# A change to a kernel

A Trainium2 kernel in Tile for eight cores. Each change is traced through the code before it is run; then its result is given, and at the end why.

## The inputs

From the reference program:

~~~python
D_MODEL = 1024
BATCH = 1
SEQ = 512
DEPTH = 1
HEAD_DIM = 64
A_HEADS = 8
A_WIDTH = A_HEADS * HEAD_DIM
DECAY_LORA = 64
ICLR_LORA = 64
GATE_LORA = 160
GN_EPS = 64e-5
B_HEADS = 8
B_WIDTH = B_HEADS * HEAD_DIM
MOBA_BLOCK = 256
MOBA_TOP_K = 3
MOBA_Q_CHUNK = 16
FFN_HIDDEN = ((8 * D_MODEL // 3 + 255) // 256) * 256
RMS_EPS = 1e-6
SHIFT_WIDTH = 3 * A_WIDTH + DECAY_LORA + ICLR_LORA + GATE_LORA
PROJ_WIDTH = SHIFT_WIDTH + 3 * B_WIDTH + 2 * D_MODEL
kernel_name = "hybrid_rwkv7_moba_gated_block"
_drawn_inputs = setup_float32
def setup_float32(seed: int = 0) -> dict:
    key = jax.random.key(0)
    ks = jax.random.split(key, 22)
    L = DEPTH
    f32 = jnp.float32
    def nrm(k, shape, scale):
        return jax.random.normal(k, shape, f32) * scale
    return {
        "x": nrm(ks[0], (BATCH, SEQ, D_MODEL), 1.0),
        "norm_mix_g": 1.0 + nrm(ks[1], (L, D_MODEL), 0.02),
        "w_in": nrm(ks[2], (L, D_MODEL, PROJ_WIDTH), D_MODEL ** -0.5),
        "mu_shift": jax.random.uniform(ks[3], (L, SHIFT_WIDTH), f32),
        "w0": jax.random.uniform(ks[4], (L, A_WIDTH), f32, -6.0, 0.0),
        "w_decay_up": nrm(ks[5], (L, DECAY_LORA, A_WIDTH), 0.5 * DECAY_LORA ** -0.5),
        "a0": nrm(ks[6], (L, A_WIDTH), 0.5),
        "w_iclr_up": nrm(ks[7], (L, ICLR_LORA, A_WIDTH), ICLR_LORA ** -0.5),
        "w_gate_up": nrm(ks[8], (L, GATE_LORA, A_WIDTH), GATE_LORA ** -0.5),
        "k_k": 0.85 + nrm(ks[9], (L, A_WIDTH), 0.05),
        "k_a": 1.0 + nrm(ks[10], (L, A_WIDTH), 0.05),
        "r_k": nrm(ks[11], (L, A_HEADS, HEAD_DIM), 0.1),
        "ln_x_w": 1.0 + nrm(ks[12], (L, A_WIDTH), 0.02),
        "ln_x_b": nrm(ks[13], (L, A_WIDTH), 0.02),
        "w_up_a": nrm(ks[14], (L, A_WIDTH, D_MODEL), A_WIDTH ** -0.5),
        "w_up_b": nrm(ks[15], (L, B_WIDTH, D_MODEL), B_WIDTH ** -0.5),
        "w_o": nrm(ks[16], (L, D_MODEL, D_MODEL), D_MODEL ** -0.5),
        "norm_ffn_g": 1.0 + nrm(ks[17], (L, D_MODEL), 0.02),
        "w_ffn_in": nrm(ks[18], (L, D_MODEL, 2 * FFN_HIDDEN), D_MODEL ** -0.5),
        "w_ffn_out": nrm(ks[19], (L, FFN_HIDDEN, D_MODEL), FFN_HIDDEN ** -0.5),
        "norm_final_g": 1.0 + nrm(ks[20], (D_MODEL,), 0.02),
    }
def setup_float32(seed=0):
    import zlib
    import numpy as np
    out = dict(_drawn_inputs(seed))
    spreads = {}
    factors = {'norm_mix_g': 3.801,
     'w_decay_up': 7.212,
     'k_k': 27.079,
     'k_a': 3.041,
     'ln_x_w': 61.998,
     'ln_x_b': 59.278,
     'norm_ffn_g': 11.659,
     'norm_final_g': 8.763}
    for name, (base, spread) in spreads.items():
        noise = np.random.default_rng([zlib.crc32(name.encode()), seed]).standard_normal(out[name].shape)
        drawn = base * np.exp(spread * noise) if base else spread * noise
        out[name] = __import__('jax').numpy.asarray(drawn.astype(out[name].dtype))
    for name, factor in factors.items():
        out[name] = (out[name] * factor).astype(out[name].dtype)
    return out
def setup_inputs():
    return {k: jnp.asarray(v).astype(jnp.bfloat16) for k, v in setup_float32(0).items()}
~~~

## The kernel

This version passes the check below. Parts that the changes do not touch are left out, as marked.

~~~python
import contextlib
import ml_dtypes
import numpy as np
import concourse.bass as bass
from concourse import mybir
BF = mybir.dt.bfloat16
F = mybir.dt.float32
ALU = mybir.AluOpType
ACT = mybir.ActivationFunctionType
KAPPA = 0.5 * float(np.exp(-0.5))
GROUPS = [list(range(8))]
def input_shard_spec():
    eight = ("core_a", "core_b", "hbm")
    spec = {"x": (None, eight, None), "w_ffn_out": (None, eight, None), "r_k": (None, eight, None)}
    for n in ("w0", "a0", "k_k", "k_a", "ln_x_w", "ln_x_b"):
        spec[n] = (None, eight)
    for n in ("w_decay_up", "w_iclr_up"):
        spec[n] = (None, None, eight)
    return spec
def _consts():
    p = np.arange(128)
    c = {}
    c["ident"] = np.eye(128)
    same = (p[:, None] // 64) == (p[None, :] // 64)
    s, t = p[:, None], p[None, :]
    l21 = same & (s % 64 < 32) & (t % 64 >= 32)
    tt, ss = p[:, None] % 32, np.arange(32)[None, :]
    lv = []
    for b in (1, 2, 4, 8, 16):
        lv.append((tt // (2 * b) == ss // (2 * b)) & (tt % (2 * b) >= b) & (ss % (2 * b) < b))
    lev1T = (tt // 2 == ss // 2) & (ss % 2 >= 1) & (tt % 2 < 1)
    c["lev01"] = np.concatenate([lv[0], lev1T], 1)
    c["lev"] = np.concatenate(lv[1:], 1)
    c["i32"] = tt == ss
    c["mMD"] = np.concatenate([same & (s < t), same & (s <= t)], 1)
    c["mLE"] = np.concatenate([l21, same & (s <= t)], 1)
    c["neg_qk"] = np.where(p[None, :] > p[:, None], -1e20, 0.0)
    c["neg_kq"] = np.where(p[:, None] > p[None, :], -1e20, 0.0)
    sm = np.zeros((128, 2, 32))
    for k in range(2):
        for q in range(128):
            sm[q, k, k * 16 + q % 16] = 1.0
    c["sumM"] = sm.reshape(128, 64)
    c["pair"] = (p[:, None] % 32 == p[None, :] % 32) & same
    cols, off = {}, 0
    for k, v in c.items():
        cols[k] = (off, v.shape[1])
        off += v.shape[1]
    arr = np.concatenate([np.asarray(v, np.float32) for v in c.values()], 1).astype(ml_dtypes.bfloat16)
    return arr, cols
def kernel(tc, ins, outs):
    nc = tc.nc
    out = outs[0]
    pid = nc.sync.partition_id()
    with contextlib.ExitStack() as st:
        sb = st.enter_context(tc.sbuf_pool(name="sb", bufs=1))
        pp = st.enter_context(tc.psum_pool(name="pp", bufs=1))
        cnt = [0]
        def S(shape, dt=BF, name=None, tag=None, bufs=1):
            cnt[0] += 1
            nm = f"{name or 's'}_{cnt[0]}"
            return sb.tile(shape, dt, name=nm, tag=tag or nm, bufs=bufs)
        BUFS = {"pj": 3, "ch": 4, "tp": 1}
        def PM(tag, shape=(128, 512), dt=F):
            cnt[0] += 1
            return pp.tile(list(shape), dt, name=f"{tag}_{cnt[0]}", tag=tag, bufs=BUFS[tag])
        sync, act, dve, pe, pool = nc.sync, nc.scalar, nc.vector, nc.tensor, nc.gpsimd
        mm = pe.matmul
        def load(dst, src, **kw):
            sync.dma_start(out=dst, in_=src, **kw)
        def colv(ap):
            return ap.rearrange("(p o) -> p o", o=1)
        xt = S([64, 1024], name="xt")
# ... lines 74 to 78 left out
        def C(k):
            o, n = ccol[k]
            return cst[:, o : o + n]
# ... lines 82 to 86 left out
        def cols(base, n=64):
            return w_in[:, :, bass.ds(pid * n + base, n)]
        wl = S([128, 8, 128], name="wl")
        load(wl[:], w_in[:, :, 1536:1664])
        wkr = S([128, 8, 128], name="wkr")
        load(wkr[:, :, 0:64], cols(512))
        load(wkr[:, :, 64:128], cols(0))
        prm = S([128, 12], name="prm")
        prf = S([128, 12], F, name="prf")
        pool.memset(prm[:], 0.0)
        mu = ins["mu_shift"][0]
# ... lines 98 to 103 left out
        load(wda[64:128], ins["w_iclr_up"][0])
        man = tc.manual_schedule(engines={mybir.EngineType.PE, mybir.EngineType.Activation, mybir.EngineType.DVE, mybir.EngineType.Pool})
        man.__enter__()
        dz = S([128, 512], name="dz")
        dve.memset(dz[:, 0:256], 0.0)
        pool.memset(dz[:, 256:512], 0.0)
        wm = PM("pj")
        def warm(n, cols_=512):
            for _ in range(n):
                mm(wm[:, 0:cols_], dz[:, 0:128], dz[:, 0:cols_], start=True, stop=True)
        warm(7)
        halfneg = S([128, 4], F, name="halfneg")
        pool.memset(halfneg[:], -0.5)
        identf = S([128, 128], F, name="identf")
        pool.tensor_copy(identf[:], ident)
        onec = S([128, 1], name="onec")
        pool.memset(onec[:], 1.0)
        junk = S([64, 2, 512], BF, name="junk")
        ss1 = S([64, 2], F, name="ss1")
        act.activation(junk[:, 0, :], xt[:, 0:512], ACT.Square, scale=1.0 / 32, accum_out=ss1[:, 0:1])
        dve.scalar_tensor_tensor(junk[:, 1, :], xt[:, 512:1024], 1.0 / 1024, xt[:, 512:1024], ALU.mult, ALU.mult, accum_out=ss1[:, 1:2])
        ptx = PM("tp", (128, 8, 64), BF)
        for k in range(8):
            pe.transpose(ptx[:, k, :], xt[:, 128 * k : 128 * k + 128], ident[0:64, 0:64])
        ms1 = S([64, 1], F, name="ms1")
        dve.scalar_tensor_tensor(ms1[:], ss1[:, 1:2], 1e-6, ss1[:, 0:1], ALU.add, ALU.add)
        rs1 = S([64, 1], F, name="rs1")
        pool.tensor_tensor(rs1[:], ms1[:], halfneg[0:64, 0:1], ALU.pow)
        xg = S([128, 8, 64], F, name="xg")
        dve.tensor_tensor(xg[:], ptx[:], g1[:].unsqueeze(2).to_broadcast([128, 8, 64]), ALU.mult)
        xoT = S([128, 8, 64], name="xoT")
        act.copy(xoT[:], ptx[:])
        pbc = PM("ch", (128, 64))
        mm(pbc[:], rs1[:].to_broadcast([64, 128]), identf[0:64, 0:64])
        hTo = S([128, 8, 64], name="hTo")
        dve.tensor_tensor(hTo[:], xg[:], pbc[:].unsqueeze(1).to_broadcast([128, 8, 64]), ALU.mult)
        warm(17)
        hT = S([128, 9, 512], name="hT", tag="hT")
        def exchange(dst, src, **pat):
            with tc.collective(replica_groups=GROUPS, shared_outs=[dst], sems=1) as cc:
                (recv,) = cc.sems
                inc = cc.remote_dma_broadcast_einops(dst, src, remote_sem=recv, **pat)
                cc.wait_inc(recv, inc, acquire=[dst])
        exchange(hT[:, 1:9], hTo[:].rearrange("p k t -> p (k t)"), repeat="R p f -> S p R f")
        hTv = hT[:, 1:9].rearrange("p r (k t) -> p k r t", t=64)
        scr = S([1, 8], name="scr")
        dve.memset(hT[:, 0, :], 0.0)
        load(scr[:], hTo[0:1, 0, 0:8])
        wvv = S([128, 8, 128], name="wvv")
        wqk = S([128, 8, 128], name="wqk")
        load(wvv[:, :, 0:64], cols(1024))
        load(wvv[:, :, 64:128], cols(2848))
        lo = ccol["neg_qk"][0]
        load(cst[:, 128:lo], cdram[:, 128:lo])
        load(wqk[:, :, 0:64], cols(1824))
        load(wqk[:, :, 64:128], cols(2336))
        load(cst[:, lo:], cdram[:, lo:])
        pos = np.arange(512)
        al = np.zeros((8, 2, 512), np.float32)
        for h in range(8):
            al[h, 0] = (pos % 256) * 2.0 ** -(h + 1)
            al[h, 1] = (pos // 256) * 256 * 2.0 ** -(h + 1)
        aldram = nc.inline_tensor(al.astype(ml_dtypes.bfloat16), name="alibi")
        KA = S([128, 512], name="KA")
        QA = S([128, 512], name="QA")
        pool.memset(KA[64:128, :], 0.0)
        pool.memset(KA[64:65, :], 1.0)
        pool.memset(QA[64:128, :], 0.0)
        pool.memset(QA[96:98, :], 1.0)
        load(KA[96:98, :], aldram[bass.ds(pid, 1)].rearrange("o r t -> (o r) t"))
        rkc = S([64, 1], name="rkc")
        load(rkc[:], colv(ins["r_k"][0].flatten()))
        lnw = S([128, 64], name="lnw")
        lnb = S([128, 64], name="lnb")
        load(lnw[:], ins["ln_x_w"][0].partition_broadcast(128))
        load(lnb[:], ins["ln_x_b"][0].partition_broadcast(128))
        wgd = S([128, 8, 160], name="wgd")
        load(wgd[:], w_in[:, :, 1664:1824])
        mugd = S([128, 2], name="mugd")
        pool.memset(mugd[:], 0.0)
        load(mugd[:, 0:1], colv(mu[1664:1792]))
        load(mugd[0:32, 1:2], colv(mu[1792:1824]))
        wgu = S([128, 512], name="wgu")
        wgu2 = S([32, 512], name="wgu2")
        load(wgu[:], ins["w_gate_up"][0][0:128])
        load(wgu2[:], ins["w_gate_up"][0][128:160])
# ... lines 190 to 192 left out
        hpv = S([128, 8], name="hpv")
        load(hpv[:], hT[:, bass.ds(pid, 1), :].rearrange("p o (k t) -> p (o k) t", t=64)[:, :, 63], allow_slow_non_contiguous=True)
        wup = S([128, 8, 1024], name="wup", tag="wup")
        for r in range(0, 8, 2):
# ... lines 197 to 204 left out
        for k in range(0, 8, 4):
            for j in range(2):
                load(wfi[:, k : k + 4, j, :], w_fi[:, k : k + 4, bass.ds(pid * 352 + 2816 * j, 352)])
        wfo = S([128, 3, 1024], name="wfo")
        load(wfo[:, 0:2, :], ins["w_ffn_out"][0][0:256].rearrange("(k p) c -> p k c", p=128))
        load(wfo[0:96, 2, :], ins["w_ffn_out"][0][256:352])
        gf = S([128, 512], name="gf")
        for p_ in range(2):
            for h in range(2):
                o = 64 * p_ + 32 * h
                load(gf[o : o + 32, :], ins["norm_final_g"][512 * h : 512 * h + 512].partition_broadcast(32))
        dve.tensor_copy(prf[:], prm[:])
        dve.tensor_copy(prf[64:128, 3:6], prf[0:64, 3:6])
        dve.tensor_copy(prf[64:128, 1:2], prf[0:64, 0:1])
        om = S([128, 12], F, name="om")
        dve.tensor_scalar(om[:], prf[:], -1.0, 1.0, ALU.mult, ALU.add)
        hb = S([128, 2], F, name="hb")
        dve.tensor_scalar(hb[:], prf[:, 3:5], 0.5, None, ALU.mult)
        c21 = S([128, 2], F, name="c21")
        dve.tensor_scalar(c21[0:64, 0:1], prf[0:64, 6:7], 0.5, None, ALU.mult)
        dve.tensor_scalar(c21[0:64, 1:2], prf[0:64, 6:7], -0.5, 1.0, ALU.mult, ALU.add)
        pool.memset(c21[64:128, :], -0.5)
        rmask = S([128, 512], BF, name="rmask")
        pool.memset(rmask[:], 1.0)
        pool.memset(rmask[:].rearrange("p (c t) -> p c t", t=64)[:, :, 0:1], 0.0)
        man.__exit__(None, None, None)
        def proj(ps, w, lohi=(0, 512)):
            r0, r1 = lohi[0] // 64, lohi[1] // 64
            for k in range(8):
                mm(ps[:].rearrange("p (r t) -> p r t", t=64), w[:, k, :], hTv[:, k, r0:r1], start=k == 0, stop=k == 7)
        HS = [(0, 0, 256), (1, 256, 512)]
        H_ = lambda shape, dt, nm: [S(shape, dt, name=nm) for _ in range(2)]
        def shift(o, pss_, j, n, sc_tag):
            t = S([128, 256], F, name="tsh", tag=sc_tag, bufs=2)
            act.activation(t[:], pss_[n][:], ACT.Copy, scale=om[:, j : j + 1])
            dve.scalar_tensor_tensor(o[n][:, 1:256], pss_[n][:, 0:255], prf[:, j : j + 1], t[:, 1:256], ALU.mult, ALU.add)
            if n == 0:
                pool.tensor_copy(o[0][:, 0:1], t[:, 0:1])
            else:
                dve.scalar_tensor_tensor(o[1][:, 0:1], pss_[0][:, 255:256], prf[:, j : j + 1], t[:, 0:1], ALU.mult, ALU.add)
        wa, kr, vv = H_([128, 256], BF, "wa"), H_([128, 256], BF, "kr"), H_([128, 256], BF, "vv")
        psw, psk = [], []
        for n, l, h in HS:
            psw.append(PM("pj", (128, 256)))
            proj(psw[n], wl, (l, h))
        for n, l, h in HS:
            psk.append(PM("pj", (128, 256)))
            proj(psk[n], wkr, (l, h))
        twd, thw, tha = H_([64, 256], BF, "twd"), H_([128, 256], F, "thw"), H_([128, 256], BF, "tha")
        cs, kkf, sq = H_([128, 256], F, "cs"), H_([128, 256], BF, "kkf"), H_([64, 256], BF, "sq")
        fac, kb, IP = H_([128, 256], BF, "fac"), H_([128, 256], BF, "kb"), H_([128, 256], BF, "IP")
        kn, KB, KBh = H_([128, 256], BF, "kn"), H_([128, 256], BF, "KB"), H_([128, 256], BF, "KBh")
        ssb, inv = H_([128, 2], F, "ssb"), H_([128, 2], F, "inv")
        AR = H_([128, 2, 2, 128], BF, "AR")
        Pt = H_([128, 4, 65], BF, "Pt")
        DG = H_([64, 4, 64], BF, "DG")
        for n in range(2):
            pool.memset(Pt[n][:, :, 0:1], 1.0)
        pwa = []
        for n, l, h in HS:
            shift(wa, psw, 8, n, "sht")
            act.activation(twd[n][:], wa[n][0:64, :], ACT.Tanh)
            pwa.append([PM("ch", (128, 256)) for _ in range(2)])
            for j, (lw, rh) in enumerate(((wda[0:64], twd[n][:]), (wda[64:128], wa[n][64:128, :]))):
                for o in (0, 64):
                    mm(pwa[n][j][o : o + 64, :], lw, rh, start=True, stop=True, skip_group_check=True)
            shift(kr, psk, 1, n, "sht2")
            act.activation(thw[n][:], pwa[n][0][:], ACT.Tanh, scale=0.5, bias=hb[:, 0:1])
            dve.tensor_scalar(kkf[n][0:64], kr[n][0:64], prf[0:64, 5:6], None, ALU.mult)
            dve.tensor_tensor(sq[n][:], kkf[n][0:64], kkf[n][0:64], ALU.mult)
            pss = PM("ch", (128, 2))
            for i in range(2):
                mm(pss[:, i : i + 1], sq[n][:, 128 * i : 128 * i + 128], onec[0:64, :], start=i == 0, stop=True, skip_group_check=True)
            dve.tensor_scalar(ssb[n][:], pss[:], 1e-24, None, ALU.max)
            pool.tensor_tensor(inv[n][:], ssb[n][:], halfneg[:, 0:2], ALU.pow)
            dve.tensor_scalar(thw[n][:], thw[n][:], 1.0, None, ALU.add)
            dve.tensor_tensor_scan(cs[n][:], rmask[:, 0:256], thw[n][:], 0.0, ALU.mult, ALU.add)
            act.activation(tha[n][:], pwa[n][1][:], ACT.Tanh, scale=0.5, bias=hb[:, 1:2])
            act.activation(kkf[n][64:128], kr[n][0:64], ACT.Copy, scale=prf[0:64, 5:6])
            pool.tensor_scalar(fac[n][:], tha[n][:], c21[:, 0:1], c21[:, 1:2], ALU.mult, ALU.add)
            act.activation(Pt[n][:, :, 1:65], cs[n][:].rearrange("p (c t) -> p c t", t=64), ACT.Exp, scale=-KAPPA)
            act.activation(IP[n][:], cs[n][:], ACT.Exp, scale=KAPPA)
            pbk = PM("ch", (128, 256))
            for i in range(2):
                mm(pbk[:, 128 * i : 128 * i + 128], inv[n][:, i : i + 1].to_broadcast([128, 128]), identf[:], start=i == 0, stop=True, skip_group_check=True)
            dve.tensor_tensor(kn[n][:], pbk[:], kkf[n][:], ALU.mult)
            c4 = lambda ap: ap.rearrange("p (c t) -> p c t", t=64)
            i4v = lambda ap: ap.rearrange("p (i c t) -> p i c t", i=2, c=2)
            AR5 = AR[n][:].rearrange("p i a (c t) -> p i a c t", c=2)
            P4 = Pt[n][:].rearrange("p (i c) t -> p i c t", c=2)
            dve.tensor_tensor(AR5[:, :, 0], i4v(kn[n][:]), P4[:, :, :, 0:64], ALU.mult)
            dve.tensor_tensor(kb[n][64:128], kn[n][64:128], fac[n][64:128], ALU.mult)
            dve.tensor_tensor(KB[n][64:128], kb[n][64:128], IP[n][64:128], ALU.mult)
        c4 = lambda ap: ap.rearrange("p (c t) -> p c t", t=64)
        i4v = lambda ap: ap.rearrange("p (i c t) -> p i c t", i=2, c=2)
        L01, Lb, XX = [None] * 2, [None] * 2, [None] * 2
        MD, LE = H_([128, 2, 2, 128], BF, "MD"), H_([128, 2, 2, 128], BF, "LE")
        G, KBt, Vt = H_([128, 2, 128], BF, "G"), H_([128, 2, 128], BF, "KBt"), H_([128, 2, 64], BF, "Vt")
        VB = H_([128, 2, 65], BF, "VB")
        for n in range(2):
            pool.memset(VB[n][:, :, 64:65], 1.0)
        lev = C("lev").rearrange("p (b s) -> p b s", b=4)
        mk = lambda k: C(k).unsqueeze(1).to_broadcast([128, 2, 256])
        def lmat(n):
            pL = PM("ch", (128, 2, 2, 32))
            for a in range(2):
                for i in range(2):
                    for q in range(4):
                        ts = slice(32 * q, 32 * q + 32)
                        tok = slice(128 * i + 32 * q, 128 * i + 32 * q + 32)
                        x_, y_ = AR[n][64:128, i, 0, ts], KB[n][64:128, tok]
                        mm(pL[ts, a, i, :], x_ if a == 0 else y_, y_ if a == 0 else x_, start=(i == 0 and a == 0), stop=True, skip_group_check=True)
            L01[n] = S([128, 2, 2, 32], name="L01")
            dve.tensor_tensor(L01[n][:], pL[:], C("lev01").rearrange("p (a s) -> p a s", a=2).unsqueeze(2).to_broadcast([128, 2, 2, 32]), ALU.mult)
            XX[n] = S([128, 2, 2, 32], name="XX")
            dve.tensor_tensor(XX[n][:].rearrange("p a i s -> p (a i) s"), L01[n][:].rearrange("p a i s -> p (a i) s"), C("i32").unsqueeze(1).to_broadcast([128, 4, 32]), ALU.add)
            Lb[n] = S([128, 4, 2, 32], name="Lb")
            dve.tensor_tensor(Lb[n][:], pL[:, 0].unsqueeze(1).to_broadcast([128, 4, 2, 32]), lev.unsqueeze(2).to_broadcast([128, 4, 2, 32]), ALU.mult)
        def level(n, b):
            pW = PM("ch", (128, 2, 32))
            for i in range(2):
                for q in range(4):
                    ts = slice(32 * q, 32 * q + 32)
                    mm(pW[ts, i, :], Lb[n][ts, b, i, :], XX[n][ts, 1, i, :], start=i == 0, stop=True, tile_position=(32 * q, 32 * q), skip_group_check=True)
            WT = S([128, 2, 32], name="WT")
            act.copy(WT[:], pW[:])
            pX = PM("ch", (128, 2, 2, 32))
            for i in range(2):
                for q in range(4):
                    ts = slice(32 * q, 32 * q + 32)
                    mm(pX[ts, 0, i, :], WT[ts, i, :], XX[n][ts, 0, i, :], start=i == 0, stop=True, tile_position=(32 * q, 32 * q), skip_group_check=True)
                    mm(pX[ts, 1, i, :], XX[n][ts, 0, i, :], WT[ts, i, :], start=False, stop=True, tile_position=(32 * q, 32 * q), skip_group_check=True)
            XN = S([128, 2, 2, 32], name="XN")
            dve.tensor_tensor(XN[:], pX[:], XX[n][:], ALU.add)
            XX[n] = XN
        def mats(n, hp):
            p_ = PM("ch", (128, 2, 256))
            for i in range(2):
                mm(p_[:, i, :], KB[n][hp : hp + 64, 128 * i : 128 * i + 128], AR[n][hp : hp + 64, i].rearrange("p a t -> p (a t)"), start=i == 0, stop=True, skip_group_check=True)
            dst, m = (MD, "mMD") if hp == 0 else (LE, "mLE")
            dve.tensor_tensor(dst[n][:].rearrange("p i a t -> p i (a t)"), p_[:], mk(m), ALU.mult)
        def aT_(n):
            p_ = PM("tp", (128, 2, 64), BF)
            for i in range(2):
                pe.transpose(p_[:, i, :], AR[n][0:64, i, 0, :], ident[0:64, 0:64])
            act.copy(G[n][:, :, 0:64], p_[:])
        def kbT_(n):
            p_ = PM("tp", (128, 2, 128), BF)
            for i in range(2):
                pe.transpose(p_[:, i, :], KBh[n][:, 128 * i : 128 * i + 128], ident)
            act.copy(KBt[n][:], p_[:])
        def vT_(n):
            p_ = PM("tp", (128, 2, 128), BF)
            for i in range(2):
                pe.transpose(p_[:, i, :], vv[n][:, 128 * i : 128 * i + 128], ident)
            act.copy(Vt[n][:], p_[:, :, 0:64])
            act.copy(VB[n][:, :, 0:64], p_[:, :, 64:128])
        def mv_(n):
            p_ = PM("ch", (128, 2, 64))
            for i in range(2):
                mm(p_[:, i, :], MD[n][:, i, 0, :], Vt[n][:, i, :], start=i == 0, stop=True, skip_group_check=True)
            act.copy(G[n][:, :, 64:128], p_[:])
        def scaled(n):
            AR5 = AR[n][:].rearrange("p i a (c t) -> p i a c t", c=2)
            P4 = Pt[n][:].rearrange("p (i c) t -> p i c t", c=2)
            pool.tensor_tensor(kb[n][0:64], kr[n][0:64], fac[n][0:64], ALU.mult)
            dve.tensor_tensor(KB[n][0:64], kb[n][0:64], IP[n][0:64], ALU.mult)
            for hp in (0, 64):
                dve.tensor_tensor(AR5[hp : hp + 64, :, 1], i4v(kr[n][64:128, :]), P4[64:128, :, :, 1:65], ALU.mult)
            pool.tensor_tensor(c4(KBh[n][:]), c4(KB[n][:]), Pt[n][:, :, 64:65].to_broadcast([128, 4, 64]), ALU.mult)
            pool.tensor_tensor(DG[n][:], ident[0:64, 0:64].unsqueeze(1).to_broadcast([64, 4, 64]), Pt[n][0:64, :, 64:65].to_broadcast([64, 4, 64]), ALU.mult)
        psv = []
        for n in range(2):
            lmat(n)
        for n, l, h in HS:
            psv.append(PM("pj", (128, 256)))
            proj(psv[n], wvv, (l, h))
        for n in range(2):
            level(n, 0)
        for n in range(2):
            scaled(n)
            mats(n, 0)
        for n in range(2):
            level(n, 1)
        for n in range(2):
            shift(vv, psv, 2, n, "sht")
            vT_(n)
            aT_(n)
        for n in range(2):
            level(n, 2)
        for n in range(2):
            mv_(n)
# ... lines 397 to 400 left out
        def applyX(n, rhs):
            pz = PM("ch", (128, 2, 128))
            for i in range(2):
                for q in range(4):
                    ts = slice(32 * q, 32 * q + 32)
                    mm(pz[ts, i, :], XX[n][ts, 1, i, :], rhs[ts, i, :], start=i == 0, stop=True, tile_position=(32 * q, 32 * q), skip_group_check=True)
            return pz
        Z0, G2, Z = H_([128, 2, 128], BF, "Z0"), H_([128, 2, 128], BF, "G2"), H_([128, 2, 128], BF, "Z")
        FT, H, GT = H_([64, 2, 2, 64], BF, "FT"), H_([64, 2, 2, 64], F, "H"), H_([64, 2, 128], BF, "GT")
        pY = [None] * 2
        def solve(n):
            pz = applyX(n, G[n])
            act.copy(Z0[n][:], pz[:])
            pg = PM("ch", (128, 2, 128))
            for i in range(2):
                mm(pg[:, i, :], LE[n][:, i, 0, :], Z0[n][:, i, :], start=i == 0, stop=True, skip_group_check=True)
            dve.tensor_tensor(G2[n][:], pg[:], G[n][:], ALU.add)
            pz = applyX(n, G2[n])
            act.copy(Z[n][:], pz[:])
# ... lines 420 to 440 left out
        add = S([128, 4, 64], name="add")
        def step(c):
            n, i, h = c // 4, (c // 2) % 2, c % 2
            pS = PM("ch", (64, 64))
            mm(pS[:], FT[n][:, i, h, :], Sb[:, c, :])
            dve.tensor_tensor(Sb[:, c + 1, :], pS[:], H[n][:, i, h, :], ALU.add)
        def ybase(n):
            pGT = PM("ch", (64, 2, 128))
            for i in range(2):
                mm(pGT[:, i, :], Z[n][:, i, 0:64], LE[n][:, i, 1, :], start=i == 0, stop=True, skip_group_check=True)
            dve.tensor_tensor(GT[n][:], pGT[:], AR[n][0:64, :, 1, :], ALU.add)
            pY[n] = PM("ch", (128, 2, 64))
            for i in range(2):
                mm(pY[n][:, i, :], LE[n][:, i, 1, :], Z[n][:, i, 64:128], start=i == 0, stop=False, skip_group_check=True)
                mm(pY[n][:, i, :], MD[n][:, i, 1, :], Vt[n][:, i, :], start=False, stop=False, skip_group_check=True)
        def ychunk(c):
            n, i, h = c // 4, (c // 2) % 2, c % 2
            rs = slice(64 * h, 64 * h + 64)
            mm(pY[n][rs, i, :], GT[n][:, i, rs], Sb[:, c, :], start=False, stop=True, skip_group_check=True)
        def stats(i):
            py = pY[i // 2][:, i % 2, :]
            dve.bn_stats(st6[:, i, :], py)
            dve.bn_aggr(mv[:, i, :], st6[:, i, :])
            dve.tensor_scalar(ve[:, i : i + 1], mv[:, i, 1:2], 64e-5, None, ALU.add)
            pool.tensor_tensor(rsd[:, i : i + 1], ve[:, i : i + 1], halfneg[:, 0:1], ALU.pow)
            dve.scalar_tensor_tensor(yc[:, i, :], py, mv[:, i, 0:1], lnw[:], ALU.subtract, ALU.mult)
        def yout(i):
            dve.scalar_tensor_tensor(yab[:, i, 0:64], yc[:, i, :], rsd[:, i : i + 1], add[:, i, :], ALU.mult, ALU.add)
        def ytr(i):
            pty = PM("tp", (128, 128), BF)
            pe.transpose(pty[:], yab[:, i, :], ident)
            act.copy(yT[:, 128 * i : 128 * i + 128], pty[:])
# ... lines 473 to 475 left out
        def bonus(n):
            pool.tensor_copy(rk[n][:], kr[n][64:128, :])
            pool.tensor_tensor(rk[n][:], rk[n][:], kb[n][0:64], ALU.mult)
            pbn = PM("ch", (128, 2))
            for i in range(2):
                mm(pbn[:, i : i + 1], rk[n][:, 128 * i : 128 * i + 128], rkc[:], start=i == 0, stop=True, skip_group_check=True)
            act.copy(bon[:, 2 * n : 2 * n + 2], pbn[:])
            nn = slice(2 * n, 2 * n + 2)
            pool.tensor_tensor(tmpb[:, nn], Vt[n][:], bon[:, nn].unsqueeze(2).to_broadcast([128, 2, 64]), ALU.mult)
            pool.tensor_tensor(add[:, nn], tmpb[:, nn], lnb[:].unsqueeze(1).to_broadcast([128, 2, 64]), ALU.add)
# ... lines 486 to 509 left out
        stats(2)
        ychunk(6)
        ychunk(7)
        stats(3)
        yout(2)
        yout(3)
        psq = PM("pj")
        proj(psq, wqk)
        act.activation(QA[0:64, :], psq[0:64, :], ACT.Copy, scale=0.125)
        act.copy(KA[0:64, :], psq[64:128, :])
        mx = S([128, 4], F, name="mx")
        mxb = S([128, 4], name="mxb")
        QB = S([128, 512], name="QB")
        for i in range(4):
            n = 128 * (i + 1)
            pq = PM("pj", (128, n))
            mm(pq[:], QA[0:98, 128 * i : n], KA[0:98, 0:n], start=True, stop=False)
            mm(pq[:, 128 * i : n], ident, C("neg_qk"), start=False, stop=True)
            dve.tensor_reduce(mx[:, i : i + 1], pq[:], mybir.AxisListType.X, ALU.max)
        pool.tensor_scalar(mxb[:], mx[:], -1.0, None, ALU.mult)
        pool.tensor_copy(QB[:], QA[:])
        pmr = PM("pj")
        for i in range(4):
            mm(pmr[64:65, 128 * i : 128 * i + 128], mxb[:, i : i + 1], ident, start=i == 0, stop=True, skip_group_check=True)
        act.copy(QB[64:65, :], pmr[64:65, :])
        pex = []
        po_ = None
        for j in range(4):
            n = 512 - 128 * j
            pk = PM("pj", (128, n))
            mm(pk[:], KA[0:98, 128 * j : 128 * j + 128], QB[0:98, 128 * j : 512], start=True, stop=False)
            mm(pk[:, 0:128], ident, C("neg_kq"), start=False, stop=True)
            pex.append(S([128, n], name="pexp"))
            act.activation(pex[j][:], pk[:], ACT.Exp)
        po_ = PM("pj", (128, 4, 65))
# ... lines 545 to 633 left out
        TG = ("pj", "ch", "pj", "ch", "pj", "ch")
        aT = []
        for m in range(3):
            n = sizes[m]
            pgu = []
            for j in range(2):
                p_ = PM(TG[2 * m + j], (n, 512))
                for k in range(8):
                    mm(p_[:].rearrange("p (r t) -> p r t", t=64), wfi[:, k, j, 128 * m : 128 * m + n], hFv[:, k], start=k == 0, stop=k == 7)
                pgu.append(p_)
            th = S([n, 512], name="th", tag="th", bufs=2)
            act.activation(th[:], pgu[0][:], ACT.Tanh, scale=0.5)
            t1 = S([n, 512], F, name="t1", tag="t1", bufs=2)
            dve.scalar_tensor_tensor(t1[:], th[:], 1.0, pgu[0][:], ALU.add, ALU.mult)
            a_ = S([n, 4, 8, 16], name="aT")
            v3 = lambda ap: ap.rearrange("p (s t a) -> p s t a", s=8, t=4)
            dve.tensor_tensor(a_[:].rearrange("p t s a -> p s t a"), v3(t1[:]), v3(pgu[1][:]), ALU.mult)
            aT.append(a_)
        x1 = S([128, 512], F, name="x1")
        pxr = PM("tp")
        for dt in range(8):
            for p_ in range(2):
                o = 64 * p_ + 32 * (dt // 4)
                mm(pxr[o : o + 32, 128 * (dt % 4) : 128 * (dt % 4) + 128], x1T[:, dt, 32 * p_ : 32 * p_ + 32], identf[:], start=dt % 4 == 0, stop=True, tile_position=(0, o), skip_group_check=True)
        act.copy(x1[:], pxr[:])
        sumM = C("sumM").rearrange("p (t m) -> p t m", t=2)
        pairf = S([128, 128], F, name="pairf")
        pool.tensor_copy(pairf[:], C("pair"))
        par = [S([128, 2, 1024], name="par") for _ in range(2)]
        rc = [S([128, 2, 1024], name="rc") for _ in range(2)]
        x2 = S([128, 512], F, name="x2")
        jk = S([128, 512], name="jk")
        ssq = S([128, 1], F, name="ssq")
        msq = S([128, 1], F, name="msq")
# ... lines 668 to 671 left out
        def ffn_out(p_):
            e = 0
            for tt in range(2):
                t = 2 * p_ + tt
                for h in range(2):
                    po_ = PM(TG[(2 * t + h) % 6])
                    for m in range(3):
                        n = sizes[m]
                        mm(po_[:], aT[m][:, t].rearrange("p s a -> p (s a)"), wfo[0:n, m, 512 * h : 512 * h + 512], start=m == 0, stop=m == 2)
                    dst = par[p_][:, tt, 512 * h : 512 * h + 512]
                    if e % 2 == 0:
                        act.activation(dst, po_[:], ACT.Copy, scale=0.5)
                    else:
                        dve.tensor_scalar(dst, po_[:], 0.5, None, ALU.mult)
                    e += 1
        def final(p_):
# ... lines 688 to 710 left out
~~~

## The check

Each version is built for the chip and then run in the instruction-level simulator with its race detector on. The run must end, and the outputs must be finite and agree with the reference within bounds. A version can fail by a data race, a semaphore race, a deadlock, NaN or inf, wrong values, a read of memory that it has not written, or a refusal by the build. The simulator fills memory that was never written with NaN and refuses most reads of bytes that still belong to an earlier tile. Tile gives a tile its slot at its first write; tiles of one tag take their slots in the order in which the code first writes them, while other ready work may be reordered; a deadlock over slots is found when the kernel is built.

## Change 1, to the kernel above

~~~diff
--- before.py
+++ after.py
@@ -41,7 +41,6 @@
         for q in range(128):
             sm[q, k, k * 16 + q % 16] = 1.0
     c["sumM"] = sm.reshape(128, 64)
-    c["pair"] = (p[:, None] % 32 == p[None, :] % 32) & same
     cols, off = {}, 0
     for k, v in c.items():
         cols[k] = (off, v.shape[1])
@@ -114,6 +113,26 @@
         warm(7)
         halfneg = S([128, 4], F, name="halfneg")
         pool.memset(halfneg[:], -0.5)
+        KA = S([128, 512], name="KA")
+        QA = S([128, 512], name="QA")
+        mugd = S([128, 2], name="mugd")
+        c21 = S([128, 2], F, name="c21")
+        rmask = S([128, 256], BF, name="rmask")
+        dve.memset(rmask[:], 1.0)
+        dve.memset(rmask[:].rearrange("p (c t) -> p c t", t=64)[:, :, 0:1], 0.0)
+        pool.memset(KA[64:128, :], 0.0)
+        pool.memset(KA[64:65, :], 1.0)
+        pool.memset(QA[64:128, :], 0.0)
+        pool.memset(QA[96:98, :], 1.0)
+        pool.memset(mugd[:], 0.0)
+        pool.memset(c21[64:128, :], -0.5)
+        Pt = [S([128, 4, 65], BF, name="Pt") for _ in range(2)]
+        VB = [S([128, 2, 65], BF, name="VB") for _ in range(2)]
+        for n in range(2):
+            pool.memset(Pt[n][:, :, 0:1], 1.0)
+            pool.memset(VB[n][:, :, 64:65], 1.0)
+        hT = S([128, 9, 512], name="hT", tag="hT")
+        dve.memset(hT[:, 0, :], 0.0)
         identf = S([128, 128], F, name="identf")
         pool.tensor_copy(identf[:], ident)
         onec = S([128, 1], name="onec")
@@ -137,8 +156,7 @@
         mm(pbc[:], rs1[:].to_broadcast([64, 128]), identf[0:64, 0:64])
         hTo = S([128, 8, 64], name="hTo")
         dve.tensor_tensor(hTo[:], xg[:], pbc[:].unsqueeze(1).to_broadcast([128, 8, 64]), ALU.mult)
-        warm(17)
-        hT = S([128, 9, 512], name="hT", tag="hT")
+        warm(11)
         def exchange(dst, src, **pat):
             with tc.collective(replica_groups=GROUPS, shared_outs=[dst], sems=1) as cc:
                 (recv,) = cc.sems
@@ -147,7 +165,10 @@
         exchange(hT[:, 1:9], hTo[:].rearrange("p k t -> p (k t)"), repeat="R p f -> S p R f")
         hTv = hT[:, 1:9].rearrange("p r (k t) -> p k r t", t=64)
         scr = S([1, 8], name="scr")
-        dve.memset(hT[:, 0, :], 0.0)
+        pairf = S([128, 128], F, name="pairf")
+        pa_ = np.arange(128)
+        pairnp = ((pa_[:, None] % 32 == pa_[None, :] % 32) & (pa_[:, None] // 64 == pa_[None, :] // 64)).astype(np.float32)
+        pdram = nc.inline_tensor(pairnp, name="pairs")
         load(scr[:], hTo[0:1, 0, 0:8])
         wvv = S([128, 8, 128], name="wvv")
         wqk = S([128, 8, 128], name="wqk")
@@ -164,12 +185,6 @@
             al[h, 0] = (pos % 256) * 2.0 ** -(h + 1)
             al[h, 1] = (pos // 256) * 256 * 2.0 ** -(h + 1)
         aldram = nc.inline_tensor(al.astype(ml_dtypes.bfloat16), name="alibi")
-        KA = S([128, 512], name="KA")
-        QA = S([128, 512], name="QA")
-        pool.memset(KA[64:128, :], 0.0)
-        pool.memset(KA[64:65, :], 1.0)
-        pool.memset(QA[64:128, :], 0.0)
-        pool.memset(QA[96:98, :], 1.0)
         load(KA[96:98, :], aldram[bass.ds(pid, 1)].rearrange("o r t -> (o r) t"))
         rkc = S([64, 1], name="rkc")
         load(rkc[:], colv(ins["r_k"][0].flatten()))
@@ -179,8 +194,6 @@
         load(lnb[:], ins["ln_x_b"][0].partition_broadcast(128))
         wgd = S([128, 8, 160], name="wgd")
         load(wgd[:], w_in[:, :, 1664:1824])
-        mugd = S([128, 2], name="mugd")
-        pool.memset(mugd[:], 0.0)
         load(mugd[:, 0:1], colv(mu[1664:1792]))
         load(mugd[0:32, 1:2], colv(mu[1792:1824]))
         wgu = S([128, 512], name="wgu")
@@ -208,6 +221,7 @@
         wfo = S([128, 3, 1024], name="wfo")
         load(wfo[:, 0:2, :], ins["w_ffn_out"][0][0:256].rearrange("(k p) c -> p k c", p=128))
         load(wfo[0:96, 2, :], ins["w_ffn_out"][0][256:352])
+        load(pairf[:], pdram[:, :])
         gf = S([128, 512], name="gf")
         for p_ in range(2):
             for h in range(2):
@@ -220,89 +234,145 @@
         dve.tensor_scalar(om[:], prf[:], -1.0, 1.0, ALU.mult, ALU.add)
         hb = S([128, 2], F, name="hb")
         dve.tensor_scalar(hb[:], prf[:, 3:5], 0.5, None, ALU.mult)
-        c21 = S([128, 2], F, name="c21")
         dve.tensor_scalar(c21[0:64, 0:1], prf[0:64, 6:7], 0.5, None, ALU.mult)
         dve.tensor_scalar(c21[0:64, 1:2], prf[0:64, 6:7], -0.5, 1.0, ALU.mult, ALU.add)
-        pool.memset(c21[64:128, :], -0.5)
-        rmask = S([128, 512], BF, name="rmask")
-        pool.memset(rmask[:], 1.0)
-        pool.memset(rmask[:].rearrange("p (c t) -> p c t", t=64)[:, :, 0:1], 0.0)
-        man.__exit__(None, None, None)
         def proj(ps, w, lohi=(0, 512)):
             r0, r1 = lohi[0] // 64, lohi[1] // 64
             for k in range(8):
                 mm(ps[:].rearrange("p (r t) -> p r t", t=64), w[:, k, :], hTv[:, k, r0:r1], start=k == 0, stop=k == 7)
         HS = [(0, 0, 256), (1, 256, 512)]
         H_ = lambda shape, dt, nm: [S(shape, dt, name=nm) for _ in range(2)]
-        def shift(o, pss_, j, n, sc_tag):
-            t = S([128, 256], F, name="tsh", tag=sc_tag, bufs=2)
-            act.activation(t[:], pss_[n][:], ACT.Copy, scale=om[:, j : j + 1])
-            dve.scalar_tensor_tensor(o[n][:, 1:256], pss_[n][:, 0:255], prf[:, j : j + 1], t[:, 1:256], ALU.mult, ALU.add)
-            if n == 0:
-                pool.tensor_copy(o[0][:, 0:1], t[:, 0:1])
-            else:
-                dve.scalar_tensor_tensor(o[1][:, 0:1], pss_[0][:, 255:256], prf[:, j : j + 1], t[:, 0:1], ALU.mult, ALU.add)
         wa, kr, vv = H_([128, 256], BF, "wa"), H_([128, 256], BF, "kr"), H_([128, 256], BF, "vv")
-        psw, psk = [], []
-        for n, l, h in HS:
-            psw.append(PM("pj", (128, 256)))
-            proj(psw[n], wl, (l, h))
-        for n, l, h in HS:
-            psk.append(PM("pj", (128, 256)))
-            proj(psk[n], wkr, (l, h))
         twd, thw, tha = H_([64, 256], BF, "twd"), H_([128, 256], F, "thw"), H_([128, 256], BF, "tha")
         cs, kkf, sq = H_([128, 256], F, "cs"), H_([128, 256], BF, "kkf"), H_([64, 256], BF, "sq")
         fac, kb, IP = H_([128, 256], BF, "fac"), H_([128, 256], BF, "kb"), H_([128, 256], BF, "IP")
         kn, KB, KBh = H_([128, 256], BF, "kn"), H_([128, 256], BF, "KB"), H_([128, 256], BF, "KBh")
         ssb, inv = H_([128, 2], F, "ssb"), H_([128, 2], F, "inv")
         AR = H_([128, 2, 2, 128], BF, "AR")
-        Pt = H_([128, 4, 65], BF, "Pt")
         DG = H_([64, 4, 64], BF, "DG")
-        for n in range(2):
-            pool.memset(Pt[n][:, :, 0:1], 1.0)
-        pwa = []
-        for n, l, h in HS:
-            shift(wa, psw, 8, n, "sht")
+        tsw, tsk, tsv = H_([128, 256], F, "tsw"), H_([128, 256], F, "tsk"), H_([128, 256], F, "tsv")
+        psw, psk, psv, pwa, pss, pbk = ([None] * 2 for _ in range(6))
+        c4 = lambda ap: ap.rearrange("p (c t) -> p c t", t=64)
+        i4v = lambda ap: ap.rearrange("p (i c t) -> p i c t", i=2, c=2)
+        P4 = lambda n: Pt[n][:].rearrange("p (i c) t -> p i c t", c=2)
+        AR5 = lambda n: AR[n][:].rearrange("p i a (c t) -> p i a c t", c=2)
+        def half(n):
+            return (256 * n, 256 * n + 256)
+        def projw(n):
+            psw[n] = PM("pj", (128, 256))
+            proj(psw[n], wl, half(n))
+        def projk(n):
+            psk[n] = PM("pj", (128, 256))
+            proj(psk[n], wkr, half(n))
+        def t_(dst, ps, j, n):
+            act.activation(dst[n][:], ps[n][:], ACT.Copy, scale=om[:, j : j + 1])
+        def sh_(o, t, ps, j, n):
+            dve.scalar_tensor_tensor(o[n][:, 1:256], ps[n][:, 0:255], prf[:, j : j + 1], t[n][:, 1:256], ALU.mult, ALU.add)
+            if n == 0:
+                dve.tensor_copy(o[0][:, 0:1], t[0][:, 0:1])
+            else:
+                dve.scalar_tensor_tensor(o[1][:, 0:1], ps[0][:, 255:256], prf[:, j : j + 1], t[1][:, 0:1], ALU.mult, ALU.add)
+        def twd_(n):
             act.activation(twd[n][:], wa[n][0:64, :], ACT.Tanh)
-            pwa.append([PM("ch", (128, 256)) for _ in range(2)])
+        def pwa_(n):
+            pwa[n] = [PM("ch", (128, 256)) for _ in range(2)]
             for j, (lw, rh) in enumerate(((wda[0:64], twd[n][:]), (wda[64:128], wa[n][64:128, :]))):
                 for o in (0, 64):
                     mm(pwa[n][j][o : o + 64, :], lw, rh, start=True, stop=True, skip_group_check=True)
-            shift(kr, psk, 1, n, "sht2")
-            act.activation(thw[n][:], pwa[n][0][:], ACT.Tanh, scale=0.5, bias=hb[:, 0:1])
+        def th_(dst, n, j):
+            act.activation(dst[n][:], pwa[n][j][:], ACT.Tanh, scale=0.5, bias=hb[:, j : j + 1])
+        def kkl(n):
             dve.tensor_scalar(kkf[n][0:64], kr[n][0:64], prf[0:64, 5:6], None, ALU.mult)
             dve.tensor_tensor(sq[n][:], kkf[n][0:64], kkf[n][0:64], ALU.mult)
-            pss = PM("ch", (128, 2))
-            for i in range(2):
-                mm(pss[:, i : i + 1], sq[n][:, 128 * i : 128 * i + 128], onec[0:64, :], start=i == 0, stop=True, skip_group_check=True)
-            dve.tensor_scalar(ssb[n][:], pss[:], 1e-24, None, ALU.max)
+        def kku(n):
+            act.activation(kkf[n][64:128], kr[n][0:64], ACT.Copy, scale=prf[0:64, 5:6])
+        def ssq_(n):
+            pss[n] = PM("ch", (128, 2))
+            for i in range(2):
+                mm(pss[n][:, i : i + 1], sq[n][:, 128 * i : 128 * i + 128], onec[0:64, :], start=i == 0, stop=True, skip_group_check=True)
+        def ssb_(n):
+            dve.tensor_scalar(ssb[n][:], pss[n][:], 1e-24, None, ALU.max)
             pool.tensor_tensor(inv[n][:], ssb[n][:], halfneg[:, 0:2], ALU.pow)
+        def plus1(n):
             dve.tensor_scalar(thw[n][:], thw[n][:], 1.0, None, ALU.add)
-            dve.tensor_tensor_scan(cs[n][:], rmask[:, 0:256], thw[n][:], 0.0, ALU.mult, ALU.add)
-            act.activation(tha[n][:], pwa[n][1][:], ACT.Tanh, scale=0.5, bias=hb[:, 1:2])
-            act.activation(kkf[n][64:128], kr[n][0:64], ACT.Copy, scale=prf[0:64, 5:6])
+        def scan_(n):
+            dve.tensor_tensor_scan(cs[n][:], rmask[:], thw[n][:], 0.0, ALU.mult, ALU.add)
+        def fac_(n):
             pool.tensor_scalar(fac[n][:], tha[n][:], c21[:, 0:1], c21[:, 1:2], ALU.mult, ALU.add)
-            act.activation(Pt[n][:, :, 1:65], cs[n][:].rearrange("p (c t) -> p c t", t=64), ACT.Exp, scale=-KAPPA)
+        def exps(n):
+            act.activation(Pt[n][:, :, 1:65], c4(cs[n][:]), ACT.Exp, scale=-KAPPA)
             act.activation(IP[n][:], cs[n][:], ACT.Exp, scale=KAPPA)
-            pbk = PM("ch", (128, 256))
-            for i in range(2):
-                mm(pbk[:, 128 * i : 128 * i + 128], inv[n][:, i : i + 1].to_broadcast([128, 128]), identf[:], start=i == 0, stop=True, skip_group_check=True)
-            dve.tensor_tensor(kn[n][:], pbk[:], kkf[n][:], ALU.mult)
-            c4 = lambda ap: ap.rearrange("p (c t) -> p c t", t=64)
-            i4v = lambda ap: ap.rearrange("p (i c t) -> p i c t", i=2, c=2)
-            AR5 = AR[n][:].rearrange("p i a (c t) -> p i a c t", c=2)
-            P4 = Pt[n][:].rearrange("p (i c) t -> p i c t", c=2)
-            dve.tensor_tensor(AR5[:, :, 0], i4v(kn[n][:]), P4[:, :, :, 0:64], ALU.mult)
+        def bc_(n):
+            pbk[n] = PM("ch", (128, 256))
+            for i in range(2):
+                mm(pbk[n][:, 128 * i : 128 * i + 128], inv[n][:, i : i + 1].to_broadcast([128, 128]), identf[:], start=i == 0, stop=True, skip_group_check=True)
+        def knAB(n):
+            dve.tensor_tensor(kn[n][:], pbk[n][:], kkf[n][:], ALU.mult)
+            dve.tensor_tensor(AR5(n)[:, :, 0], i4v(kn[n][:]), P4(n)[:, :, :, 0:64], ALU.mult)
             dve.tensor_tensor(kb[n][64:128], kn[n][64:128], fac[n][64:128], ALU.mult)
             dve.tensor_tensor(KB[n][64:128], kb[n][64:128], IP[n][64:128], ALU.mult)
-        c4 = lambda ap: ap.rearrange("p (c t) -> p c t", t=64)
-        i4v = lambda ap: ap.rearrange("p (i c t) -> p i c t", i=2, c=2)
+        def projv(n, ks):
+            if ks[0] == 0:
+                psv[n] = PM("pj", (128, 256))
+            for k in ks:
+                mm(psv[n][:].rearrange("p (r t) -> p r t", t=64), wvv[:, k, :], hTv[:, k, 4 * n : 4 * n + 4], start=k == 0, stop=k == 7)
+        psq = []
+        def projq(ks):
+            if ks[0] == 0:
+                psq.append(PM("pj"))
+            for k in ks:
+                mm(psq[0][:].rearrange("p (r t) -> p r t", t=64), wqk[:, k, :], hTv[:, k], start=k == 0, stop=k == 7)
+        R = lambda a_, b_: list(range(a_, b_))
+        projw(0)
+        t_(tsw, psw, 8, 0)
+        sh_(wa, tsw, psw, 8, 0)
+        projw(1)
+        t_(tsw, psw, 8, 1)
+        twd_(0)
+        sh_(wa, tsw, psw, 8, 1)
+        projk(0)
+        pwa_(0)
+        t_(tsk, psk, 1, 0)
+        sh_(kr, tsk, psk, 1, 0)
+        th_(thw, 0, 0)
+        projk(1)
+        twd_(1)
+        pwa_(1)
+        th_(tha, 0, 1)
+        kkl(0)
+        plus1(0)
+        t_(tsk, psk, 1, 1)
+        th_(thw, 1, 0)
+        projv(0, R(0, 3))
+        ssq_(0)
+        scan_(0)
+        ssb_(0)
+        fac_(0)
+        kku(0)
+        sh_(kr, tsk, psk, 1, 1)
+        projv(0, R(3, 8))
+        projv(1, R(0, 4))
+        plus1(1)
+        kkl(1)
+        exps(0)
+        ssq_(1)
+        projv(1, R(4, 8))
+        bc_(0)
+        scan_(1)
+        ssb_(1)
+        fac_(1)
+        th_(tha, 1, 1)
+        kku(1)
+        exps(1)
+        projq(R(0, 4))
+        knAB(0)
+        bc_(1)
+        knAB(1)
+        man.__exit__(None, None, None)
+        projq(R(4, 8))
         L01, Lb, XX = [None] * 2, [None] * 2, [None] * 2
         MD, LE = H_([128, 2, 2, 128], BF, "MD"), H_([128, 2, 2, 128], BF, "LE")
         G, KBt, Vt = H_([128, 2, 128], BF, "G"), H_([128, 2, 128], BF, "KBt"), H_([128, 2, 64], BF, "Vt")
-        VB = H_([128, 2, 65], BF, "VB")
-        for n in range(2):
-            pool.memset(VB[n][:, :, 64:65], 1.0)
         lev = C("lev").rearrange("p (b s) -> p b s", b=4)
         mk = lambda k: C(k).unsqueeze(1).to_broadcast([128, 2, 256])
         def lmat(n):
@@ -365,20 +435,14 @@
                 mm(p_[:, i, :], MD[n][:, i, 0, :], Vt[n][:, i, :], start=i == 0, stop=True, skip_group_check=True)
             act.copy(G[n][:, :, 64:128], p_[:])
         def scaled(n):
-            AR5 = AR[n][:].rearrange("p i a (c t) -> p i a c t", c=2)
-            P4 = Pt[n][:].rearrange("p (i c) t -> p i c t", c=2)
             pool.tensor_tensor(kb[n][0:64], kr[n][0:64], fac[n][0:64], ALU.mult)
             dve.tensor_tensor(KB[n][0:64], kb[n][0:64], IP[n][0:64], ALU.mult)
             for hp in (0, 64):
-                dve.tensor_tensor(AR5[hp : hp + 64, :, 1], i4v(kr[n][64:128, :]), P4[64:128, :, :, 1:65], ALU.mult)
+                dve.tensor_tensor(AR5(n)[hp : hp + 64, :, 1], i4v(kr[n][64:128, :]), P4(n)[64:128, :, :, 1:65], ALU.mult)
             pool.tensor_tensor(c4(KBh[n][:]), c4(KB[n][:]), Pt[n][:, :, 64:65].to_broadcast([128, 4, 64]), ALU.mult)
             pool.tensor_tensor(DG[n][:], ident[0:64, 0:64].unsqueeze(1).to_broadcast([64, 4, 64]), Pt[n][0:64, :, 64:65].to_broadcast([64, 4, 64]), ALU.mult)
-        psv = []
         for n in range(2):
             lmat(n)
-        for n, l, h in HS:
-            psv.append(PM("pj", (128, 256)))
-            proj(psv[n], wvv, (l, h))
         for n in range(2):
             level(n, 0)
         for n in range(2):
@@ -387,7 +451,8 @@
         for n in range(2):
             level(n, 1)
         for n in range(2):
-            shift(vv, psv, 2, n, "sht")
+            t_(tsv, psv, 2, n)
+            sh_(vv, tsv, psv, 2, n)
             vT_(n)
             aT_(n)
         for n in range(2):
@@ -513,8 +578,7 @@
         stats(3)
         yout(2)
         yout(3)
-        psq = PM("pj")
-        proj(psq, wqk)
+        psq = psq[0]
         act.activation(QA[0:64, :], psq[0:64, :], ACT.Copy, scale=0.125)
         act.copy(KA[0:64, :], psq[64:128, :])
         mx = S([128, 4], F, name="mx")
@@ -657,8 +721,6 @@
                 mm(pxr[o : o + 32, 128 * (dt % 4) : 128 * (dt % 4) + 128], x1T[:, dt, 32 * p_ : 32 * p_ + 32], identf[:], start=dt % 4 == 0, stop=True, tile_position=(0, o), skip_group_check=True)
         act.copy(x1[:], pxr[:])
         sumM = C("sumM").rearrange("p (t m) -> p t m", t=2)
-        pairf = S([128, 128], F, name="pairf")
-        pool.tensor_copy(pairf[:], C("pair"))
         par = [S([128, 2, 1024], name="par") for _ in range(2)]
         rc = [S([128, 2, 1024], name="rc") for _ in range(2)]
         x2 = S([128, 512], F, name="x2")
~~~

### Trace

1. Hunks in order.
   - `_consts`: drops `c["pair"]`, the last column block.
   - After `halfneg`: creates KA, QA, mugd, c21, rmask (now 256 wide), Pt, VB and hT early, with their memsets on DVE and Pool.
   - `warm(17)` becomes `warm(11)`; the hT creation and its later memset go.
   - pairf becomes an F inline tensor `pdram`, loaded on sync after wfo.
   - The old creations and memsets of KA, QA, mugd, c21 and rmask go.
   - The large hunk replaces `shift` and the per-half loop with small helpers, called in a hand order inside the manual schedule. It uses tags "pj" (3) and "ch" (4). psv and psq now start there.
   - `scaled` calls `AR5(n)` and `P4(n)`; the psv block moves; vv uses `t_` and `sh_`.
   - `psq = psq[0]` replaces the late projection, and the old pairf copy goes.

2. Constants. `pair` was the last key, so the offsets of all earlier blocks stay. `load(cst[:, lo:], cdram[:, lo:])` covers whatever remains. pairf is [128,128] F and pairnp is float32 [128,128], so the DMA casts nothing. In the printed lines, `C("pair")` was used only by the removed copy. This closes.

3. Early memsets. KA rows 64 to 127 get 0, row 64 gets 1, and `load(KA[96:98, :], ...)` comes later in the code, as before. For QA, 96:98 is written after the zero. mugd is zeroed before its two loads. c21[64:128] is written by Pool, and c21[0:64] by DVE later. Pt column 0 and VB column 64 are set, and the Exp fills Pt 1:65. rmask is 256 wide, and `scan_` reads `rmask[:]` against 256 columns. The starts of each 64-block are zeroed after the ones on the same engine, an order that Tile tracks as a write after a write. All these operands are SBUF memsets.

4. hT. Does the early memset of hT[:, 0, :] collide with the broadcast? The exchange writes hT[:, 1:9], a disjoint range, and `shared_outs=[dst]` names that range. hpv reads index pid (0 to 7), written by the memset or by the exchange, and both precede the load. This closes.

5. Slots of "pj", in order of first write: wm, psw0, psw1, psk0, psk1, psv0, psv1, psq.
   - psk0 takes the slot of wm, whose last use is `warm(11)`.
   - psk1 needs the slot of psw0 or psw1, both last read by `sh_(wa, tsw, psw, 8, 1)` (psw0 through column 255); that call precedes `projk(0)`.
   - psv0 needs the other of the two, whose last reader is the same call.
   - psv1 needs the slot of psk0 or psk1, both last read by `sh_(kr, tsk, psk, 1, 1)`, which stands before `projv(1, R(0, 4))`.
   - psq needs the other of these two, with the same last reader.

   No PE instruction waits on a reader that stands behind it in the order, so there is no cycle here. psq then stays live until the KA copy, leaving two slots for any pj tiles in the omitted middle, which cannot be counted.

6. Slots of "ch": pbc, pwa00, pwa01, pwa10, pwa11, pss0, pss1, pbk0, pbk1.
   - `pwa_(1)` needs two slots while pwa00 and pwa01 may still be live. One is the fourth slot and the other is pbc's, read by hTo long before.
   - pss0 can take pwa00, whose reader `th_(thw, 0, 0)` is earlier.
   - pss1 can take pwa01, read by `th_(tha, 0, 1)`, and pbk0 can take pwa10, read by `th_(thw, 1, 0)`; both are earlier.
   - pbk1 comes after `th_(tha, 1, 1)`, the reader of pwa11.

   No wait points backwards.

7. Accumulation groups. `projv(0, R(0, 3))` starts psv0 at k=0, and `projv(0, R(3, 8))` ends it at k=7, with `ssq_(0)` between in another bank. psv1 is split 0 to 3 and 4 to 7, and psq likewise. The Trainium skill's PSUM page says a first matmul's clear covers the bank containing its output. Two live PSUM tiles do not share a bank, so the interleaved start does not disturb the open group. This closes.

8. Producer before consumer, half 0, in call order.
   - `t_(tsw, psw, 8, 0)` then `sh_(wa, ...)` writes wa0, and `twd_(0)` reads wa0.
   - `pwa_(0)` reads twd0 and wa0.
   - kr0 is written by `sh_(kr, tsk, psk, 1, 0)`.
   - `th_(thw, 0, 0)` writes thw0, `plus1(0)` and `scan_(0)` follow it, and `exps(0)` follows the scan.
   - `kkl(0)` writes sq0, `ssq_(0)` reads it, and `ssb_(0)` reads pss0 and writes inv0.
   - `th_(tha, 0, 1)` writes tha0, five calls before `projv(0, R(0, 3))`, and `fac_(0)` reads it after that.
   - `kku(0)`, `bc_(0)` and `knAB(0)` come later. Every read has an earlier write.

9. The same for half 1.
   - tsw1, wa1, twd1 and pwa1 come in order, `th_(thw, 1, 0)` precedes `plus1(1)`, and `scan_(1)` follows.
   - `sh_(kr, tsk, psk, 1, 1)` precedes `kkl(1)`, and `ssq_(1)` precedes `ssb_(1)`.
   - Then the code reads:
     `scan_(1)`, `ssb_(1)`, `fac_(1)`, `th_(tha, 1, 1)`, `kku(1)`.

   `fac_(1)` is `pool.tensor_scalar(fac[n][:], tha[n][:], c21[:, 0:1], c21[:, 1:2], ...)`, so Pool reads tha[1]. Is tha[1] written earlier by anyone? `tha` comes from `H_([128, 256], BF, "tha")`, and each S call makes its own name and tag with bufs=1. The only writer is `th_(tha, n, 1)`. For n=1 that call is the next line, after the read.

10. Could the schedule put the ACT write ahead of the Pool read? Dependencies come from the order in which the instructions are traced. The read is traced first and finds no earlier writer, and the later write is ordered behind it as a write after a read. In half 0 the write is traced before the read, so the true dependency exists only there. The manual schedule keeps the written order and adds no edge from ACT to that earlier Pool instruction. In the replaced loop, the `tha` activation stood two lines above the `fac` line. So the first access to tha[1] is a read, before its first write and hence before it has a slot.

11. Consequence. fac1 would feed `kb[n][64:128]` in `knAB(1)` and then KB1, so the data is not dead. The read itself is at fault first: no bytes of tha[1] exist yet, whether the build objects or the simulator meets NaN fill. The rest of half 1 is in order: `kku(1)`, `exps(1)`, `bc_(1)` after inv1, and `knAB(1)` last.

12. Remaining places. `psq = psq[0]` rebinds the name after the last `projq` call, and `projq(R(4, 8))` runs before it. In `sh_` for vv, psv[0] column 255 is still live when n=1 reads it. `AR5` and `P4` are functions now, and the printed callers in `scaled` match. rmask is read only by `scan_` in the printed lines. These close.

13. Weighing. Slots, banks, early memsets and accumulation splits hold on the printed lines. One fault is certain on every schedule: `fac_(1)` reads tha[1] before `th_(tha, 1, 1)` writes it. The forecast is a failure by a read of a tile never written; NaN spreading from it would be the second form, and a refusal at build the third.

Verdict before the run: it reads memory that it has not written, or goes out of bounds (chance of passing: 3 in 100).

### Result

The version read memory that it had not written, or went out of bounds.

~~~text
concourse.bass_interp.WorkerFailure: Worker process crashed during simulation: 1 (exit code 1), 2 (exit code 1), 3 (exit code 1), 4 (exit code 1), 5 (exit code 1), 6 (exit code 1), 7 (exit code 1), 8 (exit code 1)
Worker 1 raised RuntimeError: Attempt to read data for sbuf tensor tha_64_289 (id: 66) accessed memory that's uninitialized
(The other workers' errors are in this exception's `raised`, and on stderr.)
~~~

## Trying a fix

Step 9 found this fault: `fac_(1)` stands before `th_(tha, 1, 1)`, the only writer of tha[1]. The message's uninitialized SBUF tensor `tha_64_289` carries the name that `H_([128, 256], BF, "tha")` gives. The repair has to put that writer ahead of the read, as half 0 already does.

~~~diff
--- before.py
+++ after.py
@@ -361,6 +361,6 @@
         scan_(1)
         ssb_(1)
+        th_(tha, 1, 1)
         fac_(1)
-        th_(tha, 1, 1)
         kku(1)
         exps(1)
~~~

With the swap, `fac_(1)` reads tha[1] after its only writer and waits for it. The writer needs only pwa[1][1] and hb, both made earlier, and the order on each engine is unchanged because one call is on Activation and the other on Pool. pbk1 still follows the reader of pwa11. What remains is a fault hidden until now, mainly in left-out lines that take pj slots while psq stays live. Chance of passing: 88 in 100.

The patched version passed the check.

The run confirms that the swap closes the failure and that the rest of the change passes the check with it; the patched version was not run on a chip. The patch cures the fault: `fac_(1)` now depends on the call that writes its input. It gives up no part of the change and keeps the order of calls on each engine. The printed lines show no other place to mend.

## Why change 1 failed

The deciding rule is in the tool's dependency tracking: a read written before the tile's first write has no producer to wait for, and the later write can only be ordered behind it. Before the change, the loop wrote `act.activation(tha[n][:], ...)` above `pool.tensor_scalar(fac[n][:], ...)` for both halves.

A chip would be harmed too (not run): `fac[1]` would come from whatever bytes lay there and feed `knAB(1)`.

The trace in hindsight. The verdict before the run was right. Step 9 decided it, by listing the half 1 calls and finding the read one line above its only writer; step 10 added that the later write cannot help the earlier read. Step 11 is loose where it says that no bytes of tha[1] exist yet: the message speaks of the tile's memory as uninitialized, not as missing. The result settles step 11's doubt about form: the simulator refused the read itself, rather than the build objecting or NaN spreading. Step 5's remark on `pj` tiles in the omitted middle rested on left-out lines, and the patched version shows that those slots held in the check. Step 10's claim that the manual schedule keeps the written order was an assumption, though the message fits it. The trace named no second fault, and the run of the patched version showed none.

To carry over. When a loop body is split into helper calls and re-interleaved by hand for two halves, check for each half separately that every tile's writer call stands above its first reader; half 0 being right does not cover half 1.
